# A change to a kernel

A Trainium2 kernel in Tile. Each change is traced through the code before it is run; then its result is given, and at the end why.

## The inputs

From the reference program:

~~~python
D_MODEL = 1024
BATCH = 1
SEQ = 512
DEPTH = 1
CHUNK = 64
LEFT_CHUNKS = 8
BAND = LEFT_CHUNKS + 1
EPS = 1e-5
D_FF = 2816
SSD_HEADS = 16
SSD_HEAD_DIM = 64
SSD_INNER = SSD_HEADS * SSD_HEAD_DIM
SSD_GROUPS = 2
SSD_STATE = 128
CONV_WIDTH = 4
CONV_DIM = SSD_INNER + 2 * SSD_GROUPS * SSD_STATE
ATT_HEADS = 8
ATT_HEAD_DIM = 64
ATT_INNER = ATT_HEADS * ATT_HEAD_DIM
MAX_REL = 256
MIX_WIDTH = SSD_INNER + ATT_INNER
PROJ_DIM = SSD_INNER + CONV_DIM + SSD_HEADS + 3 * ATT_INNER
kernel_name = "hybrid_ssd_chunkattn_macaron_block"
_drawn_inputs = setup_inputs
def setup_inputs(seed: int = 0) -> dict:
    key = jax.random.key(seed)
    ks = jax.random.split(key, 24)
    def nrm(k, shape, scale):
        return jax.random.normal(k, shape, jnp.float32) * scale
    def gain(k, n):
        return 1.0 + nrm(k, (DEPTH, n), 0.02)
    u = jax.random.uniform(ks[10], (DEPTH, SSD_HEADS), jnp.float32)
    dt0 = jnp.exp(u * (np.log(0.1) - np.log(0.001)) + np.log(0.001))
    dt_bias = dt0 + jnp.log(-jnp.expm1(-dt0))
    a_log = jnp.log(jax.random.uniform(ks[11], (DEPTH, SSD_HEADS), jnp.float32, 1.0, 16.0))
    return {
        "x": nrm(ks[0], (BATCH, SEQ, D_MODEL), 1.0),
        "ffn1_norm": gain(ks[1], D_MODEL),
        "ffn1_w_gate": nrm(ks[2], (DEPTH, D_MODEL, D_FF), D_MODEL ** -0.5),
        "ffn1_w_up": nrm(ks[3], (DEPTH, D_MODEL, D_FF), D_MODEL ** -0.5),
        "ffn1_w_down": nrm(ks[4], (DEPTH, D_FF, D_MODEL), D_FF ** -0.5),
        "mix_norm": gain(ks[5], D_MODEL),
        "w_in": nrm(ks[6], (DEPTH, D_MODEL, PROJ_DIM), D_MODEL ** -0.5),
        "conv_w": nrm(ks[7], (DEPTH, CONV_WIDTH, CONV_DIM), CONV_WIDTH ** -0.5),
        "conv_b": nrm(ks[8], (DEPTH, CONV_DIM), 0.02),
        "dt_bias": dt_bias,
        "a_log": a_log,
        "d_skip": 1.0 + nrm(ks[12], (DEPTH, SSD_HEADS), 0.1),
        "ssd_norm": gain(ks[13], SSD_INNER),
        "rel_bias": nrm(ks[14], (DEPTH, ATT_HEADS, 2 * MAX_REL + 1), 0.1),
        "w_out": nrm(ks[15], (DEPTH, MIX_WIDTH, D_MODEL), MIX_WIDTH ** -0.5),
        "ffn2_norm": gain(ks[16], D_MODEL),
        "ffn2_w_gate": nrm(ks[17], (DEPTH, D_MODEL, D_FF), D_MODEL ** -0.5),
        "ffn2_w_up": nrm(ks[18], (DEPTH, D_MODEL, D_FF), D_MODEL ** -0.5),
        "ffn2_w_down": nrm(ks[19], (DEPTH, D_FF, D_MODEL), D_FF ** -0.5),
        "final_norm": 1.0 + nrm(ks[20], (D_MODEL,), 0.02),
    }
def setup_inputs(seed=0):
    import zlib
    import numpy as np
    out = dict(_drawn_inputs(seed))
    spreads = {}
    factors = {'ffn1_norm': 5.128,
     'mix_norm': 2.827,
     'conv_b': 13.781,
     'ssd_norm': 25.174,
     'rel_bias': 24.893,
     'ffn2_norm': 22.628,
     'final_norm': 25.744,
     'd_skip': 36.316}
    for name, (base, spread) in spreads.items():
        noise = np.random.default_rng([zlib.crc32(name.encode()), seed]).standard_normal(out[name].shape)
        drawn = base * np.exp(spread * noise) if base else spread * noise
        out[name] = __import__('jax').numpy.asarray(drawn.astype(out[name].dtype))
    for name, factor in factors.items():
        out[name] = (out[name] * factor).astype(out[name].dtype)
    return out
~~~

## The kernel

This version passes the check below. Parts that the changes do not touch are left out, as marked.

~~~python
from contextlib import ExitStack
import concourse.bass as bass
import concourse.tile as tile
from concourse import mybir
from concourse._compat import with_exitstack
from concourse.masks import make_identity
F32 = mybir.dt.float32
F32R = mybir.dt.float32r
I32 = mybir.dt.int32
AF = mybir.ActivationFunctionType
ALU = mybir.AluOpType
P = 128
SEQ = 512
D = 1024
KD = D // P
DFF = 2816
NF = DFF // P
EPS = 1e-5
NH = 16
HD = 64
AH = 8
NC = SEQ // P
NEG = -3.0e38
# ... lines 24 to 26 left out
NL = 3
C_F1, C_MIX, C_F2, C_FIN, C_SSD = 0, 8, 16, 24, 32
C_CW, C_CB, C_DS, C_DTB, C_AL = 40, 88, 100, 108, 124
NPAR = 140
@with_exitstack
def hybrid_block(ctx: ExitStack, tc, xT, par, wgu1, wd1, win, wdt, wv, wo, rbt, wgu2, wd2, out):
    nc = tc.nc
    V, S, G, T = nc.vector, nc.scalar, nc.gpsimd, nc.tensor
    pool = ctx.enter_context(tc.tile_pool(name="sb", bufs=1))
    psp = ctx.enter_context(tc.tile_pool(name="ps", bufs=1, space=bass.MemoryType.PSUM))
    uid = [0]
    def sb(tag, shape, dt=F32, bufs=1):
        uid[0] += 1
        return pool.tile(shape, dt, tag=tag, name=f"{tag}_{uid[0]}", bufs=bufs)
    def mmps():
        uid[0] += 1
        return psp.tile([P, SEQ], F32, tag="mm", name=f"mm_{uid[0]}", bufs=3)
    def aux():
        uid[0] += 1
        return psp.tile([P, SEQ], F32, tag="aux", name=f"aux_{uid[0]}", bufs=5)
    def f(ap):
        return ap.bitcast(F32)
# ... lines 49 to 62 left out
    cst = sb("s48", [P, 3, P], F32R)
    gt, onl = cst[:, 0], cst[:, 1:3]
    G.affine_select(out=tri, in_=ones, pattern=[[1, P]], base=0, channel_multiplier=-1,
                    compare_op=ALU.is_ge, fill=0.0)
    gtf = sb("fa", [P, P], bufs=3)
    G.affine_select(out=gtf, in_=ones, pattern=[[-1, P]], base=-1, channel_multiplier=1,
                    compare_op=ALU.is_ge, fill=0.0)
# ... lines 70 to 74 left out
    S.copy(out=onl, in_=onf)
    def load(dram, n, c):
        raw = sb("raw", [P, n, c], bufs=4)
        nc.sync.dma_start(out=raw, in_=dram)
        return raw
    def wsplit(src):
        hi = sb("whi", list(src.shape), F32R, bufs=4)
        S.copy(out=hi, in_=src)
        lo = sb("wlo", list(src.shape), F32R, bufs=4)
        V.tensor_tensor(out=lo, in0=src, in1=f(hi), op=ALU.subtract)
        return hi, lo
    class Job:
        def __init__(self, split, *moves):
            self.split, self.moves, self.parts = split, list(moves), None
        def move(self, ahead, force=False):
            while self.moves and (force or ahead <= self.moves[0][0]):
                lead, after, fn = self.moves[0]
                if after and after.parts is None:
                    assert not force
                    return
                fn()
                self.moves.pop(0)
    class Stream:
        def __init__(self):
            self.jobs, self.done, self.used, self.look = [], 0, 0, 3
        def add(self, dram, n, c):
            sub = SEQ // c
            raw = []
            jobs = []
            for a in range(0, n, sub):
                moves = [(5, None, lambda: raw.append(load(dram, n, c)))] if a == 0 else []
                jobs.append(Job(lambda a=a: wsplit(raw[0][:, a:min(n, a + sub)]), *moves))
            self.jobs += jobs
        def get(self):
            i = self.used
            self.used += 1
            while self.done < min(len(self.jobs), i + 1 + self.look):
                job = self.jobs[self.done]
                job.move(0, True)
                job.parts = job.split()
                self.done += 1
            for n in range(self.done, min(len(self.jobs), i + 12)):
                self.jobs[n].move(n - i)
            return self.jobs[i].parts
    ws = Stream()
    def mm3(ps, sh, sl, mh, ml, start, stop, skip=False):
        T.matmul(ps, lhsT=sh, rhs=mh, start=start, stop=False, skip_group_check=skip)
        T.matmul(ps, lhsT=sh, rhs=ml, start=False, stop=False, skip_group_check=skip)
        T.matmul(ps, lhsT=sl, rhs=mh, start=False, stop=stop, skip_group_check=skip)
    def split_act(src, wcol, hi, lo):
        S.activation(out=hi, in_=src, func=AF.Copy, scale=wcol)
        V.scalar_tensor_tensor(out=lo, in0=src, scalar=wcol, in1=f(hi), op0=ALU.mult, op1=ALU.subtract)
    def add_squares(acc, src, first, eng=None):
        if first:
            S.activation(out=acc, in_=src, func=AF.Square)
        else:
            sq = sb("fh", [P, SEQ], bufs=2)
            S.activation(out=sq, in_=src, func=AF.Square)
            (eng or V).tensor_tensor(out=acc, in0=acc, in1=sq, op=ALU.add)
    def rsqrt_tiny(v, n):
        t = sb("rq_t", [P, n], I32)
        V.tensor_scalar(out=t, in0=v.bitcast(I32), scalar1=1, scalar2=None, op0=ALU.logical_shift_right)
        y = sb("rq_y", [P, n], I32)
        V.tensor_scalar(out=y, in0=t, scalar1=-1.0, scalar2=float(0x5F3759DF), op0=ALU.mult, op1=ALU.add)
        yf = y.bitcast(F32)
        for i in range(3):
            q = sb("rq_q", [P, n])
            V.tensor_tensor(out=q, in0=yf, in1=yf, op=ALU.mult)
            r = sb("rq_r", [P, n])
            V.scalar_tensor_tensor(out=r, in0=q, scalar=-0.5, in1=v, op0=ALU.mult, op1=ALU.mult)
            y2 = sb(f"rq_o{i % 2}", [P, n])
            V.scalar_tensor_tensor(out=y2, in0=r, scalar=1.5, in1=yf, op0=ALU.add, op1=ALU.mult)
            yf = y2
        return yf
    def rstd_rows(ps, m, n):
        v = sb("rq_v", [P, m])
        V.tensor_scalar(out=v, in0=ps[:, 0:m], scalar1=1.0 / n, scalar2=EPS, op0=ALU.mult, op1=ALU.add)
        return rsqrt_tiny(v, m)
    def rstd_begin(acc, n):
        ps = aux()
        for t in range(NC):
            T.matmul(ps[:, t:t + 1], lhsT=acc[:, t * P:(t + 1) * P], rhs=ones[:, 0:1], start=True, stop=True)
        r = rstd_rows(ps, NC, n)
        return diag_parts(r, NC, sb("s51", [P, NC, P], F32R), sb("acc", [P, NC, P], F32R)), r
    def diag_parts(r, n, dh, dl):
        W3 = [P, n, P]
        rh = sb("rq_h", [P, n], F32R)
        V.tensor_copy(out=rh, in_=r)
        rl = sb("rq_t", [P, n])
        V.tensor_tensor(out=rl, in0=r, in1=f(rh), op=ALU.subtract)
        for d, c in ((dh, f(rh)), (dl, rl)):
            V.tensor_tensor(out=d, in0=ident.unsqueeze(1).broadcast_to(W3), in1=c.unsqueeze(2).broadcast_to(W3),
                            op=ALU.mult)
        return dh, dl
    def spread(ps, dg):
        for n, d in enumerate(dg):
            T.matmul(ps, lhsT=onesr, rhs=d.rearrange("p a b -> p (a b)"), start=(n == 0), stop=(n == 1))
    def rstd_end(dg):
        pb = aux()
        spread(pb, dg)
        rs = sb("rstd", [P, SEQ], bufs=2)
        S.copy(out=rs, in_=pb)
        return rs
    def xw_pair(k):
        t = sb(f"xw{k}", [P, 2, SEQ], F32R)
        return t[:, 0], t[:, 1]
    def xw_tiles():
        p = [xw_pair(k) for k in range(KD)]
        return [hi for hi, _ in p], [lo for _, lo in p]
    wide = {}
    GROUPS = {22: 8, 36: 4, 40: 4, 44: 4, 52: 4}
    def group(i):
        for g, n in GROUPS.items():
            if g <= i < g + n:
                return g
        return None
    def wide_tile(g, dt=F32R):
        if g not in wide or wide[g][0] != dt:
            wide[g] = dt, sb(f"s{g}", [P, GROUPS[g], SEQ], dt)
        return wide[g][1]
    def slot(i, shape=None, dt=F32R):
        g = group(i)
        if g is not None:
            t = wide_tile(g, dt)[:, i - g]
            if shape:
                t = t[:, 0:shape[1] * shape[2]].rearrange("p (a b) -> p a b", a=shape[1])
            return t
        return sb(f"s{i}", shape or [P, SEQ], dt)
    def xw_slot(k):
        return lambda: xw_pair(k)
    HS = SEQ // 2
    LO, HI = slice(0, HS), slice(HS, SEQ)
    ND = NF // 2
    HSLOT = (22, 26, 36, 44)
    BLOCKS = ((0, 4), (4, 8), (8, 11))
    turn = [0]
    def usplit(src):
        i = turn[0] % 4
        turn[0] += 1
        hi = sb(f"xw{2 * i}", list(src.shape), F32R)
        S.copy(out=hi, in_=src)
        lo = sb(f"xw{2 * i + 1}", list(src.shape), F32R)
        V.tensor_tensor(out=lo, in0=src, in1=f(hi), op=ALU.subtract)
        return hi, lo
    def program(n_last):
        out = [("P", p, d) for p, d in (("A11", 0), ("A21", 0), ("A12", 0), ("P5", 1), ("P1", 1), ("A22", 0), ("P6", 1),
                                        ("P2", 1), ("P7", 1))]
        for d in range(2, ND):
            out += [("P", p, e) for p, e in (("P5", d), ("P1", d), ("P3", d - 1), ("P4", d - 1), ("P6", d), ("P2", d),
                                             ("P7", d))]
            for n in range(2):
                if d == BLOCKS[n][1]:
                    out += [("D", n, o, c) for o in range(KD) for c in range(2)]
        out += [("D", 2, 0, 0), ("P", "P3", ND - 1), ("P", "P4", ND - 1), ("D", 2, 1, 0), ("D", 2, 0, 1), ("D", 2, 1, 1)]
        return out + [("D", 2, o, c) for o in range(2, KD - n_last) for c in range(2)]
    def ffn_weights(wgu, wd, n_last=0):
        bufs, jobs = {}, {}
        def view(d):
            if d not in bufs:
                t = wide_tile((40, 52)[d // 2 % 2], F32)[:, 2 * (d % 2):2 * (d % 2) + 2]
                bufs[d] = t.rearrange("p a (k c) -> p a k c", c=P)
            return bufs[d]
        def plain(key, src):
            def go():
                bufs[key] = sb("raw", [P, 2, 4, P], bufs=4)
                nc.sync.dma_start(out=bufs[key], in_=src)
            return go
        def first(d):
            return lambda: nc.sync.dma_start(out=view(d), in_=wgu[d, 2])
        def more(get, src):
            return lambda: G.dma_start(out=get(), in_=src, accum_op=ALU.add)
        for step in program(n_last):
            if step[0] == "P":
                p, d = step[1:]
                sum_ = lambda d=d: view(d)
                A = wgu[d]
                if p[0] == "A":
                    n = ("A11", "A12", "A21", "A22").index(p)
                    j = Job(lambda p=p: usplit(bufs[p]), (5, None, plain(p, A[n])))
                elif p == "P1":
                    j = Job(lambda d=d: usplit(bufs["g", d]), (5, None, plain(("g", d), A[0])))
                elif p == "P2":
                    j = Job(lambda d=d: usplit(bufs["g2", d]), (4, None, plain(("g2", d), A[1])))
                elif p == "P4":
                    j = Job(lambda d=d: usplit(bufs["u2", d]), (4, None, plain(("u2", d), A[3])))
                elif p == "P5":
                    j = Job(lambda d=d: usplit(view(d)), (10, jobs.get(("P3", d - 4)), first(d)),
                            (7, None, more(sum_, A[3])))
                elif p == "P6":
                    j = Job(lambda d=d: usplit(view(d)), (6, jobs["P5", d], more(sum_, A[0])))
                elif p == "P7":
                    j = Job(lambda d=d: usplit(bufs["g", d]), (6, jobs["P1", d], more(lambda d=d: bufs["g", d], A[2])))
                else:
                    j = Job(lambda d=d: usplit(view(d)), (6, jobs["P6", d], more(sum_, A[1])))
                jobs[p, d] = j
                ws.jobs.append(j)
            else:
                n, o, c = step[1:]
                if c == 0:
                    a, b = 2 * BLOCKS[n][0], 2 * BLOCKS[n][1]
                    at = len(ws.jobs)
                    ws.add(wd[o, :, a:b, :], b - a, P)
                    late = ws.jobs.pop() if (n, o) in ((2, 0), (2, 1)) else None
                    if late:
                        jobs["late", o] = late
                elif ("late", o) in jobs and n == 2:
                    ws.jobs.append(jobs["late", o])
    class XCombos:
        def __init__(self, wcol):
            self.wcol = wcol
            it = iter(list(range(4, 22)) + list(range(30, 36)))
            two = lambda: (slot(next(it)), slot(next(it)))
            self.b1, self.b2, self.t23 = [[two() for _ in range(4)] for _ in range(3)]
            self.xw = wide_tile(22, F32)
        def half(self, t, j):
            return [p[:, (j % 2) * HS:(j % 2 + 1) * HS] for p in t[j // 2]]
        def col(self, k):
            return pt[:, self.wcol + k:self.wcol + k + 1]
        def base(self, src, k):
            split_act(src, self.col(k), *(self.b1 + self.b2)[k])
        def weigh(self, src, k):
            if k < 4:
                S.activation(out=self.xw[:, k], in_=src, func=AF.Copy, scale=self.col(k))
            else:
                V.tensor_scalar(out=self.xw[:, k], in0=src, scalar1=self.col(k), scalar2=None, op0=ALU.mult)
        def sum1(self):
            x1 = self.xw[:, 0:4]
            V.tensor_tensor(out=x1[:, :, LO], in0=x1[:, :, LO], in1=x1[:, :, HI], op=ALU.subtract)
        def sums23(self):
            x1, x2 = self.xw[:, 0:4], self.xw[:, 4:8]
            V.tensor_tensor(out=x1[:, :, HI], in0=x2[:, :, HI], in1=x1[:, :, HI], op=ALU.subtract)
            V.scalar_tensor_tensor(out=x2[:, :, HI], in0=x2[:, :, HI], scalar=-1.0, in1=x1[:, :, LO], op0=ALU.mult,
                                   op1=ALU.subtract)
        def sum4(self):
            x2 = self.xw[:, 4:8]
            V.scalar_tensor_tensor(out=x2[:, :, LO], in0=x2[:, :, HI], scalar=-1.0, in1=x2[:, :, LO], op0=ALU.mult,
                                   op1=ALU.subtract)
        def split(self, d, src):
            S.copy(out=d[0], in_=src)
            V.tensor_tensor(out=d[1], in0=src, in1=f(d[0]), op=ALU.subtract)
        def parts1(self):
            for k in range(4):
                self.split([p[:, HI] for p in self.b1[k]], self.xw[:, k, LO])
        def two(self, dst):
            return [p.rearrange("p (a b) -> p a b", a=2) for p in dst]
        def parts23(self, k):
            self.split(self.two(self.t23[k]), self.xw[:, k::4, HI])
        def parts4(self):
            self.t4 = [(slot(2 * i), slot(2 * i + 1)) for i in range(2)]
            for i in range(2):
                self.split(self.two(self.t4[i]), self.xw[:, 4 + 2 * i:6 + 2 * i, LO])
        def moving(self, p, k):
            if p == "P4":
                return self.half(self.t4, k)
            if p[0] == "A":
                return (self.b1, self.b2)[p in ("A12", "A22")][k]
            t, h = {"P1": (self.b1, LO), "P5": (self.b1, HI), "P2": (self.b2, LO), "P3": (self.b2, HI),
                    "P6": (self.t23, HI), "P7": (self.t23, LO)}[p]
            return [a[:, h] for a in t[k]]
    def ffn(xc, early, after, last=None, n_last=0):
        st = {}
        hh, hl = {}, {}
        rs = []
        early = early(rs)
        def h_tiles(d):
            q = HSLOT[d % 4]
            th, tl = [wide_tile(group(q))[:, i - group(q):i - group(q) + 2] for i in (q, q + 2)]
            for j in range(2):
                hh[2 * d + j], hl[2 * d + j] = th[:, j], tl[:, j]
            return th, tl
        def plain(p):
            if not st:
                st["A1"], st["A2"] = [mmps(), mmps()], [aux(), aux()]
            wh, wl = ws.get()
            for k in range(4):
                for j in range(2):
                    mm3(st["A" + p[1]][j], wh[:, j, k], wl[:, j, k], *xc.moving(p, k), p[2] == "1" and k == 0,
                        p[2] == "2" and k == 3)
        def plain_end():
            th, tl = h_tiles(0)
            for j in range(2):
                a = sb("fa", [P, SEQ], bufs=3)
                V.tensor_tensor(out=a, in0=st["A1"][j], in1=rs[0], op=ALU.mult)
                s = sb("fs", [P, SEQ], bufs=2)
                S.activation(out=s, in_=a, func=AF.Silu)
                V.tensor_tensor(out=s, in0=s, in1=rs[1], op=ALU.mult)
                h = sb("fh", [P, SEQ], bufs=2)
                V.scalar_tensor_tensor(out=h, in0=st["A2"][j], scalar=-1.0, in1=s, op0=ALU.mult, op1=ALU.mult)
                S.copy(out=th[:, j], in_=h)
                V.tensor_tensor(out=tl[:, j], in0=h, in1=f(th[:, j]), op=ALU.subtract)
            del st["A1"], st["A2"]
        def run(p, d):
            if d not in st:
                st[d] = dict(X=mmps(), L=aux(), H=aux(), c=slot(49 + 2 * (d % 2), None, F32))
            e = st[d]
            wh, wl = ws.get()
            ps = e[{"P2": "L", "P5": "H", "P3": "H"}.get(p, "X")]
            for j in range(2):
                for k in range(4):
                    mh, ml = xc.moving(p, k)
                    for n, (sw, m) in enumerate(((wh, mh), (wh, ml), (wl, mh))):
                        T.matmul(ps[:, j * HS:(j + 1) * HS], lhsT=sw[:, j, k], rhs=m,
                                 start=(p in ("P1", "P2", "P5") and j == 0 and k == 0 and n == 0),
                                 stop=(k == 3 and n == 2), skip_group_check=True)
            if p == "P1":
                e["a"] = sb("fa", [P, SEQ], bufs=3)
                S.copy(out=e["a"], in_=ps)
            elif p == "P6":
                e["b"] = sb("fu", [P, SEQ], bufs=2)
                S.copy(out=e["b"], in_=ps)
            elif p == "P7":
                S.copy(out=e["c"], in_=ps)
                V.tensor_tensor(out=e["a"], in0=e["L"], in1=e["a"], op=ALU.add)
                V.tensor_tensor(out=e["c"], in0=e["H"], in1=e["c"], op=ALU.add)
            elif p == "P3":
                V.tensor_tensor(out=e["b"], in0=e["H"], in1=e["b"], op=ALU.add)
                e["s"] = []
                for t, h in (("a", LO), ("b", HI)):
                    g = e[t].rearrange("p (j a) -> p j a", j=2)
                    V.tensor_tensor(out=g, in0=g, in1=rs[0][:, h].unsqueeze(1).broadcast_to([P, 2, HS]), op=ALU.mult)
                    s = sb("fs", [P, SEQ], bufs=2)
                    S.activation(out=s, in_=e[t], func=AF.Silu)
                    s3 = s.rearrange("p (j a) -> p j a", j=2)
                    V.tensor_tensor(out=s3, in0=s3, in1=rs[1][:, h].unsqueeze(1).broadcast_to([P, 2, HS]), op=ALU.mult)
                    e["s"].append(s)
            elif p == "P4":
                th, tl = h_tiles(d)
                for u, s, h in ((ps, e["s"][0], LO), (e["c"], e["s"][1], HI)):
                    t = sb("fh", [P, SEQ], bufs=2)
                    V.tensor_tensor(out=t, in0=u, in1=s, op=ALU.mult)
                    t3 = t.rearrange("p (j a) -> p j a", j=2)
                    S.copy(out=th[:, :, h], in_=t3)
                    V.tensor_tensor(out=tl[:, :, h], in0=t3, in1=f(th[:, :, h]), op=ALU.subtract)
                del st[d]
        def add(o, ps):
            V.tensor_tensor(out=x[:, o], in0=x[:, o], in1=ps, op=ALU.add)
        pss = {}
        for i, step in enumerate(program(n_last)):
            if step[0] == "P":
                if step[1][0] == "A":
                    plain(step[1])
                else:
                    run(*step[1:])
                if next(early, None):
                    plain_end()
                continue
            n, o, c = step[1:]
            if c == 0:
                pss[o] = mmps()
            a, b = 2 * BLOCKS[n][0], 2 * BLOCKS[n][1]
            wh, wl = ws.get()
            for k in range(a + 4 * c, min(a + 4 * c + 4, b)):
                mm3(pss[o], wh[:, (k - a) % 4], wl[:, (k - a) % 4], hh[k], hl[k], k == a, k == b - 1)
            if c == 1:
                add(o, pss[o])
                if n == 2:
                    after(o)
        if last:
            a, b = 2 * BLOCKS[2][0], 2 * BLOCKS[2][1]
            last([hh[k] for k in range(a, b)], [hl[k] for k in range(a, b)])
    x2, accs = [], []
    def after1(o):
        if o == 0:
            x2.extend(xw_tiles())
            accs.append(sb("acc", [P, SEQ]))
        split_act(x[:, o], pt[:, C_MIX + o:C_MIX + o + 1], x2[0][o], x2[1][o])
        add_squares(accs[0], x[:, o], o == 0)
    ffn_weights(wgu1, wd1)
    raw0 = sb("raw", [P, 2, 4, P], bufs=4)
    for n in range(2):
        nc.sync.dma_start(out=x[:, 2 * n], in_=xT[:, 2 * n])
        nc.sync.dma_start(out=raw0[:, :, 2 * n:2 * n + 2], in_=wgu1[0, 0, :, :, 2 * n:2 * n + 2])
        nc.sync.dma_start(out=x[:, 2 * n + 1], in_=xT[:, 2 * n + 1])
    ws.jobs[1].move(0, True)
    nc.sync.dma_start(out=x[:, 4:6], in_=xT[:, 4:6])
    ws.jobs[2].move(0, True)
    nc.sync.dma_start(out=x[:, 6:8], in_=xT[:, 6:8])
    S.dma_start(out=dtw, in_=wdt)
    dwb = sb("s50", [P, 2, KD, 32], F32R)
    dw, dw0 = dwb[:, 0], dwb[:, 1]
    G.memset(f(dw0), 0.0)
    xc1 = XCombos(C_F1)
    def first_unit():
        turn[0] = 1
        hi, lo = [sb(f"xw{i}", [P, 2, 4, P], F32R) for i in range(2)]
        for n in range(2):
            xc1.base(x[:, 2 * n], 2 * n)
            k = slice(2 * n, 2 * n + 2)
            S.copy(out=hi[:, :, k], in_=raw0[:, :, k])
            V.tensor_tensor(out=lo[:, :, k], in0=raw0[:, :, k], in1=f(hi[:, :, k]), op=ALU.subtract)
            xc1.base(x[:, 2 * n + 1], 2 * n + 1)
        return hi, lo
    ws.jobs[0] = Job(first_unit)
    def rstd_both(rs, dg):
        pb = aux()
        spread(pb, dg)
        for scale in (1.0, -0.5):
            r = sb("rstd", [P, SEQ], bufs=2)
            S.activation(out=r, in_=pb, func=AF.Copy, scale=scale)
            rs.append(r)
    def early(xc, rs, acc, squares):
        for k in range(KD):
            xc.weigh(x[:, k], k)
        xc.sum1()
        ws.look = max(ws.look, 2)
        yield
        xc.parts1()
        squares(range(0, 4))
        ws.look = 3
        yield
        xc.sums23()
        for k in range(4):
            xc.parts23(k)
        squares(range(4, KD))
        yield
        dg, _ = rstd_begin(acc, D)
        yield
        xc.sum4()
        yield
        rstd_both(rs, dg)
        yield True
        xc.parts4()
        yield
    def early1(rs):
        for k in range(4, 8):
            xc1.base(x[:, k], k)
        yield
        acc = sb("acc", [P, SEQ])
        yield from early(xc1, rs, acc, lambda ks: [add_squares(acc, x[:, k], k == 0, G) for k in ks])
        S.copy(out=dw[:, :, 0:16], in_=dtw)
        S.copy(out=dw0[:, :, 0:16], in_=dtw)
        V.tensor_tensor(out=dw[:, :, 16:32], in0=dtw, in1=f(dw[:, :, 0:16]), op=ALU.subtract)
        yield
    ws.look = 1
    ffn(xc1, early1, after1)
    xh, xl = x2
    ZT, XT, BT, CT, QT, KT = 0, 8, 16, 18, 20, 24
    order = []
    for g in range(2):
        order += [BT + g, CT + g] + [XT + 4 * g + i for i in range(4)]
    for t in FILL1 + FILL2:
        order += ['v'] if t == 'v' else [ZT + int(t[1])] if t[0] == 'z' else [QT + int(t[1]), KT + int(t[1])]
    for t in order:
        if t == 'v':
            for i in range(4):
                ws.add(wv[:, 2 * i:2 * i + 2, :], 2, SEQ)
        else:
            ws.add(win[t], KD, P)
    for o in range(KD):
        ws.add(wo[o, :, 0:8, :], 8, P)
    for o in range(0, KD, 2):
        ws.add(wo[o:o + 2, :, 8:12, :].rearrange("o p k c -> p o k c"), 2, 4 * P)
    def proj_gen(ah, al, done):
        ps = mmps()
        for k in range(KD):
            if k % 4 == 0:
                wh, wl = ws.get()
            mm3(ps, wh[:, k % 4], wl[:, k % 4], ah[k], al[k], k == 0, k == KD - 1)
            if k % 2 == 1 and k < KD - 1:
                yield
        done(ps)
        yield
    def conv(ci, dst, ps):
        u = sb("fa", [P, SEQ], bufs=3)
        V.tensor_tensor(out=u, in0=ps, in1=rs, op=ALU.mult)
        y = sb("fs", [P, SEQ], bufs=2)
        def cw(j):
            return pt[:, C_CW + 12 * j + ci:C_CW + 12 * j + ci + 1]
# ... lines 543 to 549 left out
    def bc(g):
        tiles = [slot(8 + 4 * g + i, None, F32) for i in range(2)]
        gens = [proj_gen(xh, xl, lambda ps, i=i: conv(8 + 2 * i + g, tiles[i], ps)) for i in range(2)]
        for i in (0, 0, 0, 1, 1, 1, 0, 1):
            next(gens[i], None)
            yield
        bf.append(tiles[0])
        cf.append(tiles[1])
# ... lines 558 to 561 left out
        th = slot(10 + 4 * g, [P, NC - 1, P], F32)
# ... lines 563 to 569 left out
        V.tensor_tensor(out=t, in0=pa.rearrange("p (c l) -> p c l", c=NC),
                        in1=tri.unsqueeze(1).broadcast_to([P, NC, P]), op=ALU.mult)
        cbm.append(t)
    Y = [slot(i, None, F32) for i in range(8)]
    def gate(i, ps):
        a = sb("fa", [P, SEQ], bufs=3)
        V.tensor_tensor(out=a, in0=ps, in1=rs, op=ALU.mult)
        z = sb("fs", [P, SEQ], bufs=2)
        S.activation(out=z, in_=a, func=AF.Silu)
        V.tensor_tensor(out=Y[i], in0=Y[i], in1=z, op=ALU.mult)
        add_squares(acc3, Y[i], i == 0)
# ... lines 581 to 599 left out
        V.tensor_tensor(out=xd.rearrange("p (h d) -> p h d", h=8), in0=pa.rearrange("p (h d) -> p h d", h=8),
                        in1=dt[:, c, heads].unsqueeze(2).broadcast_to([P, 8, HD]), op=ALU.mult)
# ... lines 602 to 605 left out
    def ssd_mask(st):
# ... lines 607 to 609 left out
        for q in range(2):
# ... lines 611 to 614 left out
            E = slot(40 + q, None, F32)
# ... lines 616 to 650 left out
        py = aux()
# ... lines 652 to 697 left out
        V.scalar_tensor_tensor(out=a, in0=ps, scalar=(-(HD ** -0.5), 1.0)[n], in1=rs, op0=ALU.mult, op1=ALU.mult)
# ... lines 699 to 716 left out
    def qk_gen(j):
        for n in range(2):
            yield from proj_gen(xh, xl, lambda ps: do_qk(j, n, ps))
    def fill_by(names):
        for t in names:
            if t == 'v':
                yield from do_v()
            elif t[0] == 'z':
                yield from proj_gen(xh, xl, lambda ps: gate(int(t[1]), ps))
            else:
                yield from qk_gen(int(t[1]))
    def fill1():
        yield from bc(1)
        for i in range(4, 8):
            yield from proj_gen(xh, xl, lambda ps: conv(i, Y[i], ps))
        yield from fill_by(FILL1)
    class Filler:
        def __init__(self, gen, total, slots):
            self.gen, self.rate, self.due = gen, total / slots, 0.0
        def __call__(self):
            self.due += self.rate
            while self.due >= 0.5:
                self.due -= 1.0
                next(self.gen, None)
# ... lines 741 to 745 left out
    for _ in range(3):
        next(bc0)
    dg, r = rstd_begin(accs[0], D)
    rcol = sb("rcol", [P, NC])
    V.tensor_copy(out=rcol, in_=r)
    for _ in range(3):
        next(bc0)
    rs = rstd_end(dg)
    acc3 = sb("acc", [P, SEQ])
    dtr = slot(44, None, F32)
    V.tensor_tensor(out=dtr[0:32], in0=ps[0:32], in1=rs[0:32], op=ALU.mult)
# ... lines 757 to 763 left out
    V.tensor_tensor(out=v0, in0=pa4[:, :, 0:16], in1=pt[:, C_DTB:C_DTB + 16].unsqueeze(1).broadcast_to(W4), op=ALU.add)
    vv = dtt[:, 1]
    V.tensor_tensor(out=vv, in0=v0, in1=pa4[:, :, 16:32], op=ALU.add)
    ab = dtt[:, 2]
    V.scalar_tensor_tensor(out=ab, in0=vv, scalar=-1.0, in1=vv, op0=ALU.mult, op1=ALU.max)
# ... lines 769 to 771 left out
    V.tensor_scalar(out=d2, in0=e, scalar1=2.0, scalar2=None, op0=ALU.add)
    r2 = dtt[:, 5]
    V.reciprocal(out=r2, in_=d2)
    zr = dtt[:, 6]
    V.tensor_tensor(out=zr, in0=e, in1=r2, op=ALU.mult)
    z2 = dtt[:, 7]
    V.tensor_tensor(out=z2, in0=zr, in1=zr, op=ALU.mult)
    hs = sb("dt8", W4)
    V.tensor_scalar(out=hs, in0=z2, scalar1=2.0 / 17.0, scalar2=None, op0=ALU.mult)
    for n in (15, 13, 11, 9, 7, 5, 3):
        V.scalar_tensor_tensor(out=hs, in0=hs, scalar=2.0 / n, in1=z2, op0=ALU.add, op1=ALU.mult)
    lp = dtt[:, 2]
    V.scalar_tensor_tensor(out=lp, in0=hs, scalar=2.0, in1=zr, op0=ALU.add, op1=ALU.mult)
    dt = sb("dt9", W4)
    V.scalar_tensor_tensor(out=dt, in0=vv, scalar=0.0, in1=lp, op0=ALU.max, op1=ALU.add)
# ... lines 787 to 789 left out
    V.scalar_tensor_tensor(out=dtA, in0=dt, scalar=-1.0, in1=ea.unsqueeze(1).broadcast_to(W4), op0=ALU.mult, op1=ALU.mult)
    dah = sb("dt11", W4, F32R)
    V.tensor_copy(out=dah, in_=dtA)
    dal = sb("dt12", W4, F32R)
    V.tensor_tensor(out=dal, in0=dtA, in1=f(dah), op=ALU.subtract)
    cd = sb("dt13", W4)
    dout = sb("dt14", W4)
    for _ in bc0:
        pass
    for i in range(4):
        for _ in proj_gen(xh, xl, lambda ps: conv(i, Y[i], ps)):
# ... lines 801 to 829 left out
    for _ in fill.gen:
        pass
    ath, atl = [], []
    def bias_tile(hd):
        traw = sb("fu", [P, SEQ], bufs=2)
        S.dma_start(out=traw, in_=rbt[hd])
        tb = sb("fh", [P, SEQ], bufs=2)
        G.tensor_scalar(out=tb, in0=traw, scalar1=-1.0, scalar2=None, op0=ALU.mult)
        G.memset(tb[0:HD, SEQ - HD:SEQ], -NEG)
        return tb
# ... lines 840 to 850 left out
        V.tensor_tensor_reduce(out=sc[:, 0:w], in0=psx[:, 0:w], in1=st["tb"][:, SEQ - w:SEQ], scale=1.0,
                               scalar=3.0e38, op0=ALU.add, op1=ALU.min, accum_out=mn)
# ... lines 853 to 856 left out
        V.reciprocal(out=ri, in_=sm)
        V.tensor_scalar(out=pr[:, 0:w], in0=pr[:, 0:w], scalar1=ri, scalar2=None, op0=ALU.mult)
# ... lines 859 to 865 left out
        for n, (t, src) in enumerate(((wide_tile(36), None), (wide_tile(40), wide_tile(36)))):
# ... lines 867 to 887 left out
        V.tensor_tensor(out=t[rows], in0=po[rows], in1=t[rows], op=ALU.add)
        S.copy(out=ath[j][rows], in_=t[rows])
        V.tensor_tensor(out=atl[j][rows], in0=t[rows], in1=f(ath[j][rows]), op=ALU.subtract)
    def fill2():
        dg, _ = rstd_begin(acc3, D)
        gh, gl = [], []
        total = 8 * len(FILL2)
        for n, _ in enumerate(fill_by(FILL2)):
# ... lines 896 to 902 left out
            yield
        def done(o, ps):
            t = sb("fa", [P, SEQ], bufs=3)
            V.tensor_tensor(out=t, in0=ps, in1=rs3, op=ALU.mult)
            V.tensor_tensor(out=x[:, o], in0=x[:, o], in1=t, op=ALU.add)
        for o in range(KD):
            yield from proj_gen(gh, gl, lambda ps: done(o, ps))
    steps = [dict(hd=hd, i=i) for hd in range(AH) for i in (3, 2, 1, 0)]
    fill = Filler(fill2(), RATE2, 2 * len(steps))
    LAG, VLAG = 2, 1
    for n in range(len(steps) + LAG + VLAG):
        if n < len(steps):
            st = steps[n]
            st["tb"] = bias_tile(st["hd"]) if st["i"] == 3 else steps[n - 1]["tb"]
            att_scores(st)
        m = n - LAG - VLAG
        if m >= 0 and steps[m]["i"] == 0:
            att_values(steps[m]["hd"])
        m = n - LAG
        if 0 <= m < len(steps):
            att_transpose(steps[m])
            fill()
        fill()
    for _ in fill.gen:
        pass
    ffn_weights(wgu2, wd2, NL)
    xc3 = XCombos(C_F2)
    accs.append(sb("acc", [P, SEQ]))
    for o in range(KD):
        wh, wl = ws.get()
        ps = mmps()
        for k in range(4):
            a = slice(k * P, (k + 1) * P)
            mm3(ps, wh[:, 0, a], wl[:, 0, a], ath[k], atl[k], k == 0, k == 3)
        V.tensor_tensor(out=x[:, o], in0=x[:, o], in1=ps, op=ALU.add)
        xc3.base(x[:, o], o)
        add_squares(accs[1], x[:, o], o == 0, G)
    def early2(rs):
        yield
        yield from early(xc3, rs, accs[1], lambda ks: None)
    def after2(o):
        if o == 0:
            accs.append(sb("acc", [P, SEQ]))
        add_squares(accs[2], x[:, o], o == 0)
        S.activation(out=x[:, o], in_=x[:, o], func=AF.Copy, scale=pt[:, C_FIN + o:C_FIN + o + 1])
        if o == 0:
            S.activation(out=sb("rq_o0", [P, 1]), in_=ones[:, 0:1], func=AF.Sqrt)
    def last2(hh, hl):
        n_k = len(hh)
        a = 2 * BLOCKS[2][0]
        wt = []
        for n, o in enumerate(range(KD - NL, KD)):
            raw = load(wd2[o, :, a:a + n_k, :], n_k, P)
            hi, lo = [sb(f"xw{i}", [P, n_k, P], F32R) for i in (2 * n, 2 * n + 1)]
            S.copy(out=hi, in_=raw)
            V.tensor_tensor(out=lo, in0=raw, in1=f(hi), op=ALU.subtract)
            wt.append((hi, lo))
        H = SEQ // 2
        sq = sb("fh", [P, SEQ], bufs=2)
        for half in range(2):
            ts_ = slice(half * H, half * H + H)
            for n, o in enumerate(range(KD - NL, KD)):
                ps = mmps()
                hi, lo = wt[n]
# ... lines 967 to 990 left out
            V.scalar_tensor_tensor(out=r, in0=q, scalar=-0.5, in1=v, op0=ALU.mult, op1=ALU.mult)
            rs = sb("rq_o0", [P, 2])
            V.scalar_tensor_tensor(out=rs, in0=r, scalar=1.5, in1=y, op0=ALU.add, op1=ALU.mult)
            dg = sb("fa", [P, 2, P], bufs=3)
            V.tensor_tensor(out=dg, in0=ident.unsqueeze(1).broadcast_to([P, 2, P]),
                            in1=rs.unsqueeze(2).broadcast_to([P, 2, P]), op=ALU.mult)
            pb = aux()
            T.matmul(pb[:, 0:H], lhsT=ones, rhs=dg.rearrange("p a b -> p (a b)"), start=True, stop=True)
            for k0, k1 in ((0, 3), (3, 6), (6, 8)):
                V.tensor_tensor(out=x[:, k0:k1, ts_], in0=x[:, k0:k1, ts_],
                                in1=pb[:, 0:H].unsqueeze(1).broadcast_to([P, k1 - k0, H]), op=ALU.mult)
                (nc.sync if k0 != 3 else S).dma_start(out=out[:, k0:k1, ts_], in_=x[:, k0:k1, ts_])
    ffn(xc3, early2, after2, last=last2, n_last=NL)
def _layout(i):
    import numpy as np
    g = {k: np.asarray(v) for k, v in i.items()}
    a = {}
    def tiles(w):
        K, M = w.shape
        return np.ascontiguousarray(w.reshape(K // P, P, M // P, P).transpose(2, 1, 0, 3))
    def cols(v):
        return v.reshape(-1, P).T
    a["xT"] = np.ascontiguousarray(g["x"][0].T.reshape(KD, P, SEQ).transpose(1, 0, 2))
    rep = lambda v: np.broadcast_to(v[None, :], (P, v.shape[0]))
    a["par"] = np.ascontiguousarray(np.concatenate(
        [cols(g["ffn1_norm"][0]), cols(g["mix_norm"][0]), cols(g["ffn2_norm"][0]), cols(g["final_norm"]),
         cols(g["ssd_norm"][0])] + [cols(g["conv_w"][0, j]) for j in range(4)] +
        [cols(g["conv_b"][0]), cols(np.repeat(g["d_skip"][0], HD)), rep(g["dt_bias"][0]), rep(g["a_log"][0])], axis=1))
    for n in (1, 2):
        a[f"wgu{n}"] = np.ascontiguousarray(np.concatenate(
            [tiles(g[f"ffn{n}_w_{w}"][0]).reshape(NF // 2, 2, P, 2, 4, P).transpose(0, 3, 2, 1, 4, 5)
             for w in ("gate", "up")], axis=1))
        a[f"wd{n}"] = tiles(g[f"ffn{n}_w_down"][0])
    w = g["w_in"][0]
    a["win"] = tiles(np.concatenate([w[:, 0:2560], w[:, 2576:3600]], axis=1))
    a["wdt"] = np.ascontiguousarray(w[:, 2560:2576].reshape(KD, P, 16).transpose(1, 0, 2))
    a["wv"] = np.ascontiguousarray(w[:, 3600:4112].reshape(KD, P, SEQ).transpose(1, 0, 2))
    a["wo"] = tiles(g["w_out"][0])
    rel = np.clip(np.arange(P)[:, None] + 384 - np.arange(SEQ)[None, :], -256, 256) + 256
    a["rbt"] = np.ascontiguousarray(g["rel_bias"][0][:, rel])
    return a
_ORDER = ["xT", "par", "wgu1", "wd1", "win", "wdt", "wv", "wo", "rbt", "wgu2", "wd2"]
def kernel(**inputs):
# ... lines 1034 to 1040 left out
    args = [nc.dram_tensor(n, arrays[n].shape, _mybir.dt.from_np(arrays[n].dtype), kind="ExternalInput").ap()
            for n in _ORDER]
    args.append(nc.dram_tensor("outT", (P, KD, SEQ), F32, kind="ExternalOutput").ap())
# ... lines 1044 to 1049 left out
~~~

## The check

Each version is built for the chip and then run in the instruction-level simulator with its race detector on. The run must end, and the outputs must be finite and agree with the reference within bounds. A version can fail by a data race, a semaphore race, a deadlock, NaN or inf, wrong values, a read of memory that it has not written, or a refusal by the build. The simulator fills memory that was never written with NaN and refuses most reads of bytes that still belong to an earlier tile. Tile gives a tile its slot at its first write; tiles of one tag take their slots in the order in which the code first writes them, while other ready work may be reordered; a deadlock over slots is found when the kernel is built.

## Change 1, to the kernel above

~~~diff
--- before.py
+++ after.py
@@ -85,10 +85,14 @@
         return hi, lo
     class Job:
         def __init__(self, split, *moves):
-            self.split, self.moves, self.parts = split, list(moves), None
+            self.split, self.moves, self.parts, self.holds = split, list(moves), None, self
         def move(self, ahead, force=False):
             while self.moves and (force or ahead <= self.moves[0][0]):
                 lead, after, fn = self.moves[0]
+                if after == "raw":
+                    after = ws.raws[-4] if len(ws.raws) > 3 else None
+                    if not after or after.parts is not None:
+                        ws.raws.append(self.holds)
                 if after and after.parts is None:
                     assert not force
                     return
@@ -96,14 +100,15 @@
                 self.moves.pop(0)
     class Stream:
         def __init__(self):
-            self.jobs, self.done, self.used, self.look = [], 0, 0, 3
+            self.jobs, self.done, self.used, self.look, self.raws = [], 0, 0, 3, []
         def add(self, dram, n, c):
             sub = SEQ // c
             raw = []
             jobs = []
             for a in range(0, n, sub):
-                moves = [(5, None, lambda: raw.append(load(dram, n, c)))] if a == 0 else []
+                moves = [(5, "raw", lambda: raw.append(load(dram, n, c)))] if a == 0 else []
                 jobs.append(Job(lambda a=a: wsplit(raw[0][:, a:min(n, a + sub)]), *moves))
+            jobs[0].holds = jobs[-1]
             self.jobs += jobs
         def get(self):
             i = self.used
@@ -124,13 +129,13 @@
     def split_act(src, wcol, hi, lo):
         S.activation(out=hi, in_=src, func=AF.Copy, scale=wcol)
         V.scalar_tensor_tensor(out=lo, in0=src, scalar=wcol, in1=f(hi), op0=ALU.mult, op1=ALU.subtract)
-    def add_squares(acc, src, first, eng=None):
+    def add_squares(acc, src, first):
         if first:
             S.activation(out=acc, in_=src, func=AF.Square)
         else:
             sq = sb("fh", [P, SEQ], bufs=2)
             S.activation(out=sq, in_=src, func=AF.Square)
-            (eng or V).tensor_tensor(out=acc, in0=acc, in1=sq, op=ALU.add)
+            V.tensor_tensor(out=acc, in0=acc, in1=sq, op=ALU.add)
     def rsqrt_tiny(v, n):
         t = sb("rq_t", [P, n], I32)
         V.tensor_scalar(out=t, in0=v.bitcast(I32), scalar1=1, scalar2=None, op0=ALU.logical_shift_right)
@@ -205,7 +210,7 @@
     HS = SEQ // 2
     LO, HI = slice(0, HS), slice(HS, SEQ)
     ND = NF // 2
-    HSLOT = (22, 26, 36, 44)
+    HSLOT = (36, 44, 22, 26)
     BLOCKS = ((0, 4), (4, 8), (8, 11))
     turn = [0]
     def usplit(src):
@@ -216,10 +221,14 @@
         lo = sb(f"xw{2 * i + 1}", list(src.shape), F32R)
         V.tensor_tensor(out=lo, in0=src, in1=f(hi), op=ALU.subtract)
         return hi, lo
-    def program(n_last):
-        out = [("P", p, d) for p, d in (("A11", 0), ("A21", 0), ("A12", 0), ("P5", 1), ("P1", 1), ("A22", 0), ("P6", 1),
-                                        ("P2", 1), ("P7", 1))]
-        for d in range(2, ND):
+    def program(plain, n_last):
+        if plain == 1:
+            out = [("A11", 0), ("A21", 0), ("A12", 0), ("P1", 1), ("P5", 1), ("A22", 0), ("P6", 1), ("P2", 1), ("P7", 1)]
+        else:
+            out = [(a, d) for d in range(plain) for a in ("A11", "A21", "A12", "A22")]
+            out += [(p, plain) for p in ("P5", "P1", "P6", "P2", "P7")]
+        out = [("P", p, d) for p, d in out]
+        for d in range(plain + 1, ND):
             out += [("P", p, e) for p, e in (("P5", d), ("P1", d), ("P3", d - 1), ("P4", d - 1), ("P6", d), ("P2", d),
                                              ("P7", d))]
             for n in range(2):
@@ -227,14 +236,14 @@
                     out += [("D", n, o, c) for o in range(KD) for c in range(2)]
         out += [("D", 2, 0, 0), ("P", "P3", ND - 1), ("P", "P4", ND - 1), ("D", 2, 1, 0), ("D", 2, 0, 1), ("D", 2, 1, 1)]
         return out + [("D", 2, o, c) for o in range(2, KD - n_last) for c in range(2)]
-    def ffn_weights(wgu, wd, n_last=0):
+    def ffn_weights(wgu, wd, plain, n_last=0):
         bufs, jobs = {}, {}
         def view(d):
             if d not in bufs:
                 t = wide_tile((40, 52)[d // 2 % 2], F32)[:, 2 * (d % 2):2 * (d % 2) + 2]
                 bufs[d] = t.rearrange("p a (k c) -> p a k c", c=P)
             return bufs[d]
-        def plain(key, src):
+        def whole(key, src):
             def go():
                 bufs[key] = sb("raw", [P, 2, 4, P], bufs=4)
                 nc.sync.dma_start(out=bufs[key], in_=src)
@@ -243,22 +252,22 @@
             return lambda: nc.sync.dma_start(out=view(d), in_=wgu[d, 2])
         def more(get, src):
             return lambda: G.dma_start(out=get(), in_=src, accum_op=ALU.add)
-        for step in program(n_last):
+        for step in program(plain, n_last):
             if step[0] == "P":
                 p, d = step[1:]
                 sum_ = lambda d=d: view(d)
                 A = wgu[d]
                 if p[0] == "A":
                     n = ("A11", "A12", "A21", "A22").index(p)
-                    j = Job(lambda p=p: usplit(bufs[p]), (5, None, plain(p, A[n])))
+                    j = Job(lambda k=(p, d): usplit(bufs[k]), (6, "raw", whole((p, d), A[n])))
                 elif p == "P1":
-                    j = Job(lambda d=d: usplit(bufs["g", d]), (5, None, plain(("g", d), A[0])))
+                    j = Job(lambda d=d: usplit(bufs["g", d]), (6, "raw", whole(("g", d), A[0])))
                 elif p == "P2":
-                    j = Job(lambda d=d: usplit(bufs["g2", d]), (4, None, plain(("g2", d), A[1])))
+                    j = Job(lambda d=d: usplit(bufs["g2", d]), (5, "raw", whole(("g2", d), A[1])))
                 elif p == "P4":
-                    j = Job(lambda d=d: usplit(bufs["u2", d]), (4, None, plain(("u2", d), A[3])))
+                    j = Job(lambda d=d: usplit(bufs["u2", d]), (5, "raw", whole(("u2", d), A[3])))
                 elif p == "P5":
-                    j = Job(lambda d=d: usplit(view(d)), (10, jobs.get(("P3", d - 4)), first(d)),
+                    j = Job(lambda d=d: usplit(view(d)), (9, jobs.get(("P3", d - 4)), first(d)),
                             (7, None, more(sum_, A[3])))
                 elif p == "P6":
                     j = Job(lambda d=d: usplit(view(d)), (6, jobs["P5", d], more(sum_, A[0])))
@@ -267,6 +276,8 @@
                 else:
                     j = Job(lambda d=d: usplit(view(d)), (6, jobs["P6", d], more(sum_, A[1])))
                 jobs[p, d] = j
+                if p == "P7":
+                    jobs["P1", d].holds = j
                 ws.jobs.append(j)
             else:
                 n, o, c = step[1:]
@@ -331,7 +342,7 @@
             t, h = {"P1": (self.b1, LO), "P5": (self.b1, HI), "P2": (self.b2, LO), "P3": (self.b2, HI),
                     "P6": (self.t23, HI), "P7": (self.t23, LO)}[p]
             return [a[:, h] for a in t[k]]
-    def ffn(xc, early, after, last=None, n_last=0):
+    def ffn(xc, n_plain, early, after, last=None, n_last=0):
         st = {}
         hh, hl = {}, {}
         rs = []
@@ -342,27 +353,29 @@
             for j in range(2):
                 hh[2 * d + j], hl[2 * d + j] = th[:, j], tl[:, j]
             return th, tl
-        def plain(p):
-            if not st:
-                st["A1"], st["A2"] = [mmps(), mmps()], [aux(), aux()]
+        def plain(p, d):
+            if p == "A11":
+                st["A1", d] = [mmps(), aux() if d else mmps()]
+            elif p == "A21":
+                st["A2", d] = [mmps(), mmps()] if d else [aux(), aux()]
             wh, wl = ws.get()
             for k in range(4):
                 for j in range(2):
-                    mm3(st["A" + p[1]][j], wh[:, j, k], wl[:, j, k], *xc.moving(p, k), p[2] == "1" and k == 0,
+                    mm3(st["A" + p[1], d][j], wh[:, j, k], wl[:, j, k], *xc.moving(p, k), p[2] == "1" and k == 0,
                         p[2] == "2" and k == 3)
-        def plain_end():
-            th, tl = h_tiles(0)
+        def plain_end(d):
+            th, tl = h_tiles(d)
             for j in range(2):
                 a = sb("fa", [P, SEQ], bufs=3)
-                V.tensor_tensor(out=a, in0=st["A1"][j], in1=rs[0], op=ALU.mult)
+                V.tensor_tensor(out=a, in0=st["A1", d][j], in1=rs[0], op=ALU.mult)
                 s = sb("fs", [P, SEQ], bufs=2)
                 S.activation(out=s, in_=a, func=AF.Silu)
                 V.tensor_tensor(out=s, in0=s, in1=rs[1], op=ALU.mult)
                 h = sb("fh", [P, SEQ], bufs=2)
-                V.scalar_tensor_tensor(out=h, in0=st["A2"][j], scalar=-1.0, in1=s, op0=ALU.mult, op1=ALU.mult)
+                V.scalar_tensor_tensor(out=h, in0=st["A2", d][j], scalar=-1.0, in1=s, op0=ALU.mult, op1=ALU.mult)
                 S.copy(out=th[:, j], in_=h)
                 V.tensor_tensor(out=tl[:, j], in0=h, in1=f(th[:, j]), op=ALU.subtract)
-            del st["A1"], st["A2"]
+            del st["A1", d], st["A2", d]
         def run(p, d):
             if d not in st:
                 st[d] = dict(X=mmps(), L=aux(), H=aux(), c=slot(49 + 2 * (d % 2), None, F32))
@@ -409,14 +422,15 @@
         def add(o, ps):
             V.tensor_tensor(out=x[:, o], in0=x[:, o], in1=ps, op=ALU.add)
         pss = {}
-        for i, step in enumerate(program(n_last)):
+        for i, step in enumerate(program(n_plain, n_last)):
             if step[0] == "P":
                 if step[1][0] == "A":
-                    plain(step[1])
+                    plain(*step[1:])
                 else:
                     run(*step[1:])
-                if next(early, None):
-                    plain_end()
+                done = next(early, None)
+                if done is not None:
+                    plain_end(done)
                 continue
             n, o, c = step[1:]
             if c == 0:
@@ -439,8 +453,9 @@
             accs.append(sb("acc", [P, SEQ]))
         split_act(x[:, o], pt[:, C_MIX + o:C_MIX + o + 1], x2[0][o], x2[1][o])
         add_squares(accs[0], x[:, o], o == 0)
-    ffn_weights(wgu1, wd1)
+    ffn_weights(wgu1, wd1, 2)
     raw0 = sb("raw", [P, 2, 4, P], bufs=4)
+    ws.raws.append(ws.jobs[0])
     for n in range(2):
         nc.sync.dma_start(out=x[:, 2 * n], in_=xT[:, 2 * n])
         nc.sync.dma_start(out=raw0[:, :, 2 * n:2 * n + 2], in_=wgu1[0, 0, :, :, 2 * n:2 * n + 2])
@@ -464,7 +479,7 @@
             V.tensor_tensor(out=lo[:, :, k], in0=raw0[:, :, k], in1=f(hi[:, :, k]), op=ALU.subtract)
             xc1.base(x[:, 2 * n + 1], 2 * n + 1)
         return hi, lo
-    ws.jobs[0] = Job(first_unit)
+    ws.jobs[0].split, ws.jobs[0].moves = first_unit, []
     def rstd_both(rs, dg):
         pb = aux()
         spread(pb, dg)
@@ -472,41 +487,41 @@
             r = sb("rstd", [P, SEQ], bufs=2)
             S.activation(out=r, in_=pb, func=AF.Copy, scale=scale)
             rs.append(r)
-    def early(xc, rs, acc, squares):
-        for k in range(KD):
-            xc.weigh(x[:, k], k)
-        xc.sum1()
-        ws.look = max(ws.look, 2)
-        yield
-        xc.parts1()
-        squares(range(0, 4))
-        ws.look = 3
-        yield
-        xc.sums23()
-        for k in range(4):
-            xc.parts23(k)
-        squares(range(4, KD))
-        yield
-        dg, _ = rstd_begin(acc, D)
-        yield
-        xc.sum4()
-        yield
-        rstd_both(rs, dg)
-        yield True
-        xc.parts4()
-        yield
     def early1(rs):
         for k in range(4, 8):
             xc1.base(x[:, k], k)
         yield
         acc = sb("acc", [P, SEQ])
-        yield from early(xc1, rs, acc, lambda ks: [add_squares(acc, x[:, k], k == 0, G) for k in ks])
+        for k in range(KD):
+            add_squares(acc, x[:, k], k == 0)
+        ws.look = 2
+        yield
+        dg, _ = rstd_begin(acc, D)
+        ws.look = 3
+        yield
+        rstd_both(rs, dg)
+        yield 0
+        for k in range(KD):
+            xc1.weigh(x[:, k], k)
+        yield
+        xc1.sum1()
+        xc1.parts1()
+        yield
+        xc1.sums23()
+        yield
+        yield 1
+        for k in range(4):
+            xc1.parts23(k)
+        xc1.sum4()
+        yield
+        xc1.parts4()
+        yield
         S.copy(out=dw[:, :, 0:16], in_=dtw)
         S.copy(out=dw0[:, :, 0:16], in_=dtw)
         V.tensor_tensor(out=dw[:, :, 16:32], in0=dtw, in1=f(dw[:, :, 0:16]), op=ALU.subtract)
         yield
     ws.look = 1
-    ffn(xc1, early1, after1)
+    ffn(xc1, 2, early1, after1)
     xh, xl = x2
     ZT, XT, BT, CT, QT, KT = 0, 8, 16, 18, 20, 24
     order = []
@@ -925,7 +940,7 @@
         fill()
     for _ in fill.gen:
         pass
-    ffn_weights(wgu2, wd2, NL)
+    ffn_weights(wgu2, wd2, 1, NL)
     xc3 = XCombos(C_F2)
     accs.append(sb("acc", [P, SEQ]))
     for o in range(KD):
@@ -936,10 +951,26 @@
             mm3(ps, wh[:, 0, a], wl[:, 0, a], ath[k], atl[k], k == 0, k == 3)
         V.tensor_tensor(out=x[:, o], in0=x[:, o], in1=ps, op=ALU.add)
         xc3.base(x[:, o], o)
-        add_squares(accs[1], x[:, o], o == 0, G)
+        add_squares(accs[1], x[:, o], o == 0)
     def early2(rs):
-        yield
-        yield from early(xc3, rs, accs[1], lambda ks: None)
+        for k in range(KD):
+            xc3.weigh(x[:, k], k)
+        yield
+        xc3.sum1()
+        dg, _ = rstd_begin(accs[1], D)
+        yield
+        xc3.parts1()
+        rstd_both(rs, dg)
+        yield
+        xc3.sums23()
+        yield
+        for k in range(4):
+            xc3.parts23(k)
+        yield
+        xc3.sum4()
+        yield 0
+        xc3.parts4()
+        yield
     def after2(o):
         if o == 0:
             accs.append(sb("acc", [P, SEQ]))
@@ -1000,7 +1031,7 @@
                 V.tensor_tensor(out=x[:, k0:k1, ts_], in0=x[:, k0:k1, ts_],
                                 in1=pb[:, 0:H].unsqueeze(1).broadcast_to([P, k1 - k0, H]), op=ALU.mult)
                 (nc.sync if k0 != 3 else S).dma_start(out=out[:, k0:k1, ts_], in_=x[:, k0:k1, ts_])
-    ffn(xc3, early2, after2, last=last2, n_last=NL)
+    ffn(xc3, 1, early2, after2, last=last2, n_last=NL)
 def _layout(i):
     import numpy as np
     g = {k: np.asarray(v) for k, v in i.items()}
~~~

### Trace

1. The hunks, in order:
 - `Job` gains `holds`, and `move` gains an `"raw"` gate over `ws.raws[-4]`.
 - `Stream` gains `raws`, and `add` points the loading job's `holds` at the last job.
 - `add_squares` loses `eng`, so the adds go to VectorE.
 - `HSLOT` becomes (36, 44, 22, 26).
 - `program(plain, n_last)` has one or two plain units.
 - `ffn_weights` renames `plain` to `whole`, keys its buffers `(p, d)`, changes leads, and sets `jobs["P1", d].holds` to P7.
 - `ffn` keys its PSUM tiles by d, and unit 1 uses mm+aux and mm+mm.
 - `raw0` is registered in `raws`, and job 0 is patched in place.
 - `early` is replaced by a new `early1` and `early2`.

2. Program for FFN1, plain=2: A11, A21, A12, A22 for d=0, the same for d=1, then P5, P1, P6, P2, P7 of d=2, then d from 3 to 10. P3/P4 of d=2 come in trip d=3. The tests `d == 4` and `d == 8` are still met. Block 0 reads `hh` 0..7, that is d=0..3, and P4 of 3 runs in trip d=4 before its D steps. Both `ffn_weights` and `ffn` call the same `program`, with (2, 0) and (1, 3), so jobs and gets line up.

3. `early1` by step:
 - A11,0: bases k=4..7.
 - A21,0: squares.
 - A12,0: `rstd_begin`.
 - A22,0: `rstd_both`, `yield 0`, then `plain_end(0)`.
 - A11,1: weigh.
 - A21,1: `sum1`, `parts1`.
 - A12,1: `sums23`.
 - A22,1: `yield 1`, then `plain_end(1)`.
 - P5,2: `parts23`, `sum4`. P1,2: `parts4`. P6,2: dw.

 `done is not None` accepts 0. `rs` has both entries before `plain_end(0)`.

4. Does `parts1` overwrite the right half of `b1` while a plain unit needs it? It writes `p[:, HI]` after A21,1 is emitted. A12 and A22 take `b2`, so only A11 and A21 need the full `b1`, and both come earlier. P5,2 then reads `b1` HI with the new contents, P6,2 reads `t23` after `parts23`, P2 and P3 read untouched `b2`, and P4,2 reads `t4`. `parts23` before `sum4` is harmless, since `sum4` writes only `x2` LO. The algebra is unchanged.

5. `early2` by step:
 - A11: weigh.
 - A21: `sum1`, `rstd_begin`.
 - A12: `parts1`, `rstd_both`.
 - P1,1: `sums23`.
 - P5,1: `parts23`.
 - A22: `sum4`, `yield 0`, `plain_end(0)`.
 - P6,1: `parts4`.

 P1 reads `b1` LO, P5 reads `b1` HI after `parts1`, P6 reads `t23` after `parts23`. P1 now precedes P5, but they start different tiles, X and H, and P6 still follows both. Each read has its writer ahead of it.

6. PSUM in FFN1. mm slots: A1,0 takes two; A1,1[0] the third; A2,1 needs two more, which reuse those read by `plain_end(0)`, already emitted after A22,0. aux: A2,0 two, row sums one, spread one, A1,1[1] one, five in all, with nothing waiting on a later instruction. P1,2's X follows `plain_end(1)`; H and L reuse released aux slots. In FFN2, A1 holds two mm, X the third; A2 two aux, and L and H follow the released statistics tiles. No cycle. Each `plain_end` operation reads one PSUM tensor, which the Trainium skill's limit for VectorE allows. Each accumulation tile is a whole bank, so its start flag clears no other group.

7. Is s22 clobbered? `xw` is `wide_tile(22, F32)`. Units 0 and 1 now go to groups 36 and 44, two views of two slots each. Unit 2 asks for group 22 as F32R, a new tile, at P4,2; the last `xw` read is `parts4`, emitted after P1,2 (FFN1) or P6,1 (FFN2, before P4 of unit 2). The new order suits the slots. Unit 4 rewrites group 36 at P4,4 in trip d=5, after block 0's D steps; unit 8 likewise after block 1. The final block sits in 36, 44 and 22, all distinct.

8. Can the new gate hit `assert not force`? At the start `raws` is job 0, then jobs 1 and 2 forced with `len` 1 and 2: no gate. First get, look 1: jobs 0 and 1 are split; job 3 loads with three entries; job 4 gates on job 0 (split), job 5 on job 1 (split), job 6 on job 2 (unsplit, returns without appending). Forced later, job 2 is done.

9. Middle trip: loads run P1 d, P4 d-1, P2 d, P1 d+1, P4 d. P4 d gates on P1 d, whose holder is P7 d, earlier in job order. P1 d+1 gates on P2 d-1; P2 d+1 on P4 d-1. In FFN2's prologue, A22 gates on A11, P2 on A21, P1,2 on A12, P4,1 on P1,1 with holder P7,1: all earlier. At the end, `late` jobs: D220 gates on P2,10, and D230 on D200, whose holder is late 0, placed before D220. Could leads of 6 and 5 load out of job order? P1 overtakes only if a lead-5 load sits closer than one position; at distance one both fall in the same pass, in order. The assertion is unreachable on these lists.

10. Raw slot lifetime: a load is emitted only after the old holder's split, so its readers are already in the program. P7's accumulate goes into `bufs["g", d]` before the P7 split, which is why P7 holds it. `last2` loads bypass `raws`, but every job is split by then.

11. Views: FFN1's first is d=2 in group 52; d=6 is the first reuse, gated by `("P3", 2)`. d=4 and 5 use group 40, with no P3 entry needed. Lead 9 for P5 only delays the first load. The xw pairs: four, and look 3 leaves jobs i..i+3 in flight, so a reused pair's matmuls are already emitted.

12. Other tags: s51 serves `rstd_begin`'s diagonal before c of d=1 (FFN2) or d=3 (FFN1); `fa`, `fs` and `fh` turn over in code order; the second `acc` tile follows the sums that read the first. In FFN2, fa holds e["a"] plus two from `plain_end`: three slots. No new SBUF tags, and no larger tile or more `bufs` under an old one, so space does not grow.

13. Parts of the attention and SSD code are left out; groups 36 and 44 may hold tiles there, but the printed output-projection reads of `ath` and `atl` come before `plain_end(0)`, and Tile orders those accesses.

14. No fault found. The riskiest new access is `parts1` on `b1` between units' plain matmuls, closed by A12/A22 selecting `b2`; next, the gate's assertion, closed by step 9. The forecast is a pass, with residual doubt over slot ordering.

Verdict before the run: it passes the check (chance of passing: 86 in 100).

### Result

The version passed the check. It also gave the right result on a Trainium2 chip.

## Why change 1 passed

A near version deadlocked:

~~~text
DeadlockException: Deadlock detected!
Tile s50_859_5088 (needed by I-5092, InstMemset from kernel.py::719) is waiting for a slot of tag 's50' of pool 'sb' (bufs=1); all of that tag's slots are held by s50_15_110.
Tile s48_919_5378 (needed by I-5381, InstMemset from kernel.py::719) is waiting for a slot of tag 's48' of pool 'sb' (bufs=1); all of that tag's slots are held by s48_9_86.
Tile s52_860_5089 (needed by I-5096, InstMemset from kernel.py::719) is waiting for a slot of tag 's52' of pool 'sb' (bufs=1); all of that tag's slots are held by s52_51_165.
[cut]
~~~

From that version to this one (the hunks that bear on the fault; 7 others are left out):

~~~diff
--- before.py
+++ after.py
@@ -206,5 +211,5 @@
     LO, HI = slice(0, HS), slice(HS, SEQ)
     ND = NF // 2
-    HSLOT = (22, 26, 36, 44)
+    HSLOT = (36, 44, 22, 26)
     BLOCKS = ((0, 4), (4, 8), (8, 11))
     turn = [0]
~~~

The easiest place to break is slot tag `s22`. `XCombos` takes `self.xw = wide_tile(22, F32)`, first written by `weigh`. With two plain units, `early1` reaches `weigh` only after `yield 0`, that is after `plain_end(0)` has written unit 0's h tiles. `HSLOT = (36, 44, 22, 26)` puts units 0 and 1 in groups 36 and 44; group 22 is first taken as F32R at P4 of d=2, after `parts4`, the last `xw` read.

With the near version's `(22, 26, 36, 44)`, `plain_end(0)` takes `s22` first. `weigh` then needs that slot, which the h tile keeps at least until block 0's "D" steps have read it. Those follow P5 of d=2, which needs `parts1` from `xw`: a cycle. The rule, first writes per tag in code order with bufs=1, is the checker's stated one.

The cut message does not name `s22`. Its holders, likely `dwb` (`s50_15_110`), `cst` (`s48_9_86`) and FFN1's group-52 weight tile, first taken for d=2 (`s52_51_165`), fit a stop inside FFN1; the waiting memsets are collateral. The earlier kernel could keep 22 first in `HSLOT` because `early` ran `weigh` before `yield True`. The added raw gate shows no cycle of its own when removed; that alone is not run.

The trace in hindsight. The forecast was right. Step 7 decided it: it moves unit 0 and 1 off group 22 and places the F32R tile after `parts4`. It did not say that the old order would cycle, and step 14 ranked `parts1` and the assertion as riskier.

Step 6 is loose in "L and H follow the released statistics tiles", if that means that both need their slots: in FFN2, A2 takes two aux slots, row sums one, spread one, so H is the fifth and needs none released; only L, the sixth, does. No cycle results either way.

Steps 8 and 9 recount correctly: job 6 gates on job 2, D220 on P2,10, D230 on D200. The result settles step 14's doubt over slot ordering and step 9's assertion. Step 13 rested on left-out lines.

To carry over. When a change moves a tile's first write later in a tag with one slot, list the first writes of that tag in code order, and check that no earlier holder's last reader depends on the later tile.
